# A change to a kernel

A Trainium2 kernel in raw Bass. Each change is traced through the code before it is run; then its result is given, and at the end why.

## The inputs

From the reference program:

~~~python
D_MODEL = 2048
BATCH = 1
SEQ = 512
DEPTH = 1
CHUNK = 64
N_PREV_CHUNKS = 8
BAND = (N_PREV_CHUNKS + 1) * CHUNK
ATTN_HEADS = 8
ATTN_HEAD_DIM = 128
ATTN_WIDTH = ATTN_HEADS * ATTN_HEAD_DIM
REL_CLIP = 128
SSM_WIDTH = D_MODEL // 2
SSM_GROUP = 16
SSM_GROUPS = SSM_WIDTH // SSM_GROUP
SSM_STATE = 64
DT_MIN = 0.001
DT_MAX = 0.1
IN_SPLITS = (ATTN_WIDTH, 2 * ATTN_WIDTH, 3 * ATTN_WIDTH, 3 * ATTN_WIDTH + SSM_WIDTH,
             3 * ATTN_WIDTH + SSM_WIDTH + D_MODEL)
IN_WIDTH = 3 * ATTN_WIDTH + SSM_WIDTH + 2 * D_MODEL
PEER_HEADS = 8
PEER_NKEYS = 128
PEER_EXPERTS = PEER_NKEYS * PEER_NKEYS
PEER_HALF = 128
PEER_QDIM = 2 * PEER_HALF
PEER_TOPK = 16
PEER_BLOCK = 128
PLE_DIM = 256
LN_EPS = 1e-5
kernel_name = "hybrid_chunk_attn_s5_peer_deepnorm"
~~~

The reference program's inputs, by name, type and shape:

~~~text
x: float32 [1, 512, 2048]
p: float32 [1, 1, 512, 256]
ln_in_g: float32 [2048]
ln_in_b: float32 [2048]
w_in: float32 [1, 2048, 8192]
attn_rel_bias: float32 [1, 8, 257]
ssm_lam_re: float32 [1, 64, 64]
ssm_lam_im: float32 [1, 64, 64]
ssm_log_dt: float32 [1, 64]
ssm_b_re: float32 [1, 64, 64, 16]
ssm_b_im: float32 [1, 64, 64, 16]
ssm_c_re: float32 [1, 64, 16, 64]
ssm_c_im: float32 [1, 64, 16, 64]
ssm_d: float32 [1, 64, 16]
w_ssm_glu: float32 [1, 1024, 1024]
w_attn_up: float32 [1, 1024, 2048]
w_ssm_up: float32 [1, 1024, 2048]
w_mix_out: float32 [1, 2048, 2048]
ln1_g: float32 [1, 2048]
ln1_b: float32 [1, 2048]
w_peer_q: float32 [1, 2048, 2048]
peer_sub_keys: float32 [1, 8, 2, 128, 128]
peer_u: float32 [1, 16384, 2048]
peer_v: float32 [1, 16384, 2048]
ple_w_in: float32 [1, 256, 2048]
ple_norm_g: float32 [1, 2048]
ple_w_gate: float32 [1, 2048, 2048]
ln2_g: float32 [1, 2048]
ln2_b: float32 [1, 2048]
~~~

## The kernel

This version passes the check below. Parts that the changes do not touch are left out, as marked.

~~~python
import concourse.bass as bass
import numpy as np
from concourse import mybir
F32 = mybir.dt.float32
F32R = mybir.dt.float32r
U32 = mybir.dt.uint32
ALU = mybir.AluOpType
ACT = mybir.ActivationFunctionType
AX = mybir.AxisListType
P = 128
S = 512
D = 2048
TT = S // P
DC = D // P
HEADS, DH = 8, 128
W2 = 1024
WC = W2 // P
GROUPS, GCH, ST = 64, 16, 64
LC = 8
NC = S // LC
# ... lines 21 to 23 left out
RH, NK, TOPK = 8, 128, 16
# ... lines 25 to 29 left out
SD = TD * P
SB_EARLY = HEADS
PAIRS = SB // 2
LAST_ORDER = ((0, 0), (0, 1), (1, 0), (1, 1), (0, 2), (1, 2))
PICKS = RH * TOPK
TURN_BANKS = 7
# ... lines 36 to 41 stand in the diff
ALPHA = 2.0 ** 0.25
SCALE = DH ** -0.5
SL = 2048
HALF = SL // 2
N_IN = 64
N_GLU = 4
N_UP = 16
N_OUT, N_Q, N_GATE = 16, 16, 16
N_U, N_V = 128, 128
AT_GLU = N_IN
AT_UP = AT_GLU + N_GLU
AT_OUT = AT_UP + N_UP
AT_Q = AT_OUT + N_OUT
# ... lines 55 to 59 left out
BLK_UP = BLK_GLU + 2 * N_GLU
BLK_OUT = BLK_UP + 2 * N_UP
BLK_Q = BLK_OUT + N_OUT
# ... lines 63 to 67 left out
EV_Q = BLK_OUT - BLK_GLU
# ... lines 69 to 92 left out
        last = eng.scalar_tensor_tensor(o_im, ta, -1.0, tb, ALU.mult, ALU.subtract)
    else:
        last = eng.tensor_tensor(o_im, ta, tb, ALU.add)
    eng.drain()
    return last
def build_trunk(nc, x, p_t, vecs, weights, band_ext, lam_re, lam_im, log_dt, b_in, c_in, d_skip,
# ... lines 99 to 105 left out
    def sb(name, shape, at, dt=F32):
# ... lines 107 to 110 left out
    whi = [sb(f"whi{i}", [P, SL], ring_at + 16 * kb + 8 * kb * i, F32R) for i in range(2)]
# ... lines 112 to 115 left out
    y_attn = sb("y_attn", [P, WC, S], c_at)
    y_ssm = sb("y_ssm", [P, WC, S], c_at + 16 * kb)
# ... lines 118 to 142 left out
    y_cs = w("y_cs", [P, LC, NC], 28)
# ... lines 144 to 168 left out
    ya_hi = sb("ya_hi", [P, WC, S], a_at, F32R)
    ya_lo = sb("ya_lo", [P, WC, S], a_at + 16 * kb, F32R)
    y2_hi = sb("y2_hi", [P, WC, S], a_at + 32 * kb, F32R)
    y2_lo = sb("y2_lo", [P, WC, S], a_at + 48 * kb, F32R)
    res = sb("res", [P, TT, D], a_at)
    emb = sb("emb", [P, TT, D], a_at + 32 * kb)
    ys_hi = w("ys_hi", [P, WC, S], 0, F32R)
    ys_lo = w("ys_lo", [P, WC, S], 16, F32R)
# ... lines 177 to 185 left out
    p_sb = w("p_sb", [P, 2, S], 64)
# ... lines 187 to 228 left out
    def block_sb(name, at, dt=F32):
# ... lines 230 to 234 left out
    p_hi = [block_sb(f"p_hi{k}", at[0], F32R) for k, at in enumerate(prod_at)]
    p_lo = [block_sb(f"p_lo{k}", at[1], F32R) for k, at in enumerate(prod_at)]
    p_sum = [block_sb(f"p_sum{k}", at[1]) for k, at in enumerate(prod_at)]
    t_at = [a_at + 48 * kb, a_at, a_at + 16 * kb, a_at + 32 * kb]
    t_hi = [sb(f"t_hi{n}", [P, WC, HN], at, F32R) for n, at in enumerate(t_at)]
    t_lo = [sb(f"t_lo{n}", [P, WC, HN], at + 8 * kb, F32R) for n, at in enumerate(t_at)]
    t_sum = [sb(f"t_sum{n}", [P, WC, HN], at + 8 * kb) for n, at in enumerate(t_at)]
# ... lines 242 to 258 left out
    ps = [nc.alloc_psum_tensor(f"bank{i}", [P, S], F32) for i in range(8)]
    ps_p, ps_s, ps_t, ps_x, ps_y = ps[0:2], ps[2:4], ps[4:6], ps[6], ps[7]
    ps_u = ps[2:4]
    out_banks = [ps[4:8], ps[0:4]]
    gate_banks = [[ps[b] for b in (2, 3, 6, 7)], [ps[b] for b in (0, 1, 4, 5)]]
# ... lines 264 to 269 stand in the diff
    res_d = dram("res_d", [TT, P, D])
    h12_d = dram("h12_d", [2, P, WC, HN])
    gate_d = dram("gate_d", [2 * DC, P, S])
    u_d = dram("u_d", [P, LC, NC])
    k_d = dram("k_d", [GCH, CB_G, (2 * LC - 1) * GCH])
# ... lines 275 to 278 left out
    band_d = dram("band_d", [HEADS, P, 2 * P])
    y_d = dram("y_d", [P, CB_G, NC])
    sem = {}
    def sm(name):
        sem[name] = nc.alloc_semaphore(name)
        return sem[name]
    raw_landed = [sm("raw_landed0"), sm("raw_landed1")]
    hi_made, lo_made, blk_done, evac = sm("hi_made"), sm("lo_made"), sm("blk_done"), sm("evac")
# ... lines 287 to 295 left out
    turn_hi, turn_lo, h0_stored = sm("turn_hi"), sm("turn_lo"), sm("h0_stored")
# ... lines 297 to 301 left out
    bu_done, h_filled, scanned, y_done = sm("bu_done"), sm("h_filled"), sm("scanned"), sm("y_done")
    y_made, y_stored, y_landed = sm("y_made"), sm("y_stored"), sm("y_landed")
    qkv_made, v_turned, v_made = sm("qkv_made"), sm("v_turned"), sm("v_made")
    sc_done, max_made, exp_made, prob_made = sm("sc_done"), sm("max_made"), sm("exp_made"), sm("prob_made")
    pt_done, pt_made, pv_done = sm("pt_done"), sm("pt_made"), sm("pv_done")
    g_stored = [sm("g_stored0"), sm("g_stored1")]
# ... lines 308 to 314 stand in the diff
    keys_landed, emb_g_landed = sm("keys_landed"), sm("emb_g_landed")
    sq_made, ms_ready, rms_ready = sm("sq_made"), sm("ms_ready"), sm("rms_ready")
    picks_made, exps_made, places_made = sm("picks_made"), sm("exps_made"), sm("places_made")
    zeros_made, zeros_laid = sm("zeros_made"), sm("zeros_laid")
    gate_placed = [sm(f"gate_placed{t}") for t in range(TD)]
# ... lines 320 to 323 left out
    branch_made = sm("branch_made")
# ... lines 325 to 353 left out
    with block:
# ... lines 355 to 359 left out
        def _(sp):
            def load_slab(n, slot):
                sp.wait_ge(lo_made, 2 * n + 1)
                sp.dma_start(raw[slot][:, :], weights[bass.ds(n, 1), :, :].rearrange("a p n -> (a p) n")
                             ).then_inc(raw_landed[slot], 16)
# ... lines 365 to 383 left out
            with sp.Fori(0, HEADS) as i:
# ... lines 385 to 387 left out
                for b in range(8):
# ... lines 389 to 391 left out
                    if b == 1:
                        sp.wait_ge(max_made, TT * i + 1)
                        bias = band_d[bass.ds(i, 1)].rearrange("a p n -> (a p) n")
                        sp.dma_start(band[:, 0:192], bias[:, 0:192]).then_inc(band_landed, 16)
                        sp.dma_start(band[64:P, 192:256], bias[64:P, 192:256]).then_inc(band_landed, 16)
                    if b == 2:
                        sp.wait_ge(u_stored, 16 * (i + 1))
                        for s in range(LC):
                            sp.dma_start(u_sc[GCH * s:GCH * (s + 1), :, :],
                                         u_d.rearrange("(g c) s n -> s c g n", c=GCH)[s]).then_inc(u_landed, 16)
                    if b == 4:
                        sp.wait_ge(k_zeroed, 33)
                        sp.wait_ge(k_stored, 32 * (i + 1) + 16)
                        for s in range(LC):
                            sp.dma_start(toep[GCH * s:GCH * (s + 1), :, :],
                                         k_d[:, :, (LC - 1 - s) * GCH:(LC - 1 - s) * GCH + P]
                                         ).then_inc(toep_landed, 16)
                    if b == 7:
                        sp.wait_ge(y_stored, 16 * (i + 1))
                        for g in range(CB_G):
                            sp.dma_start(y_cs[GCH * g:GCH * (g + 1), :, :],
                                         y_d.rearrange("(s c) g n -> g c s n", c=GCH)[g]).then_inc(y_landed, 16)
            def row(j):
                return vecs[j:j + 1, :].rearrange("a d -> (a d)").partition_broadcast(P)
            with sp.Fori(AT_GLU // 2 + 1, AT_UP // 2) as j:
                for s in range(2):
                    load_slab(2 * j + s, s)
            with sp.Fori(AT_UP // 2, AT_OUT // 2) as j:
                for s in range(2):
                    load_slab(2 * j + s, s)
            def load_wide(at, i):
                sp.wait_ge(lo_made, 2 * (at + i) + 1)
# ... lines 424 to 434 stand in the diff
            sp.dma_start(ln_b[:, :], row(3)).then_inc(ln1_landed, 16)
            sp.dma_start(pw_sb[:, :, :], ple_w).then_inc(ple_landed, 16)
            sp.dma_start(p_sb[:, :, :], p_t).then_inc(ple_landed, 16)
            for i in range(N_OUT - 4, N_OUT):
                load_wide(AT_OUT, i)
# ... lines 440 to 443 left out
            sp.wait_ge(pw_evac, 16)
            sp.dma_start(emb_g[:, :], row(4)).then_inc(emb_g_landed, 16)
            sp.dma_start(keys[:, :, :], keys_t).then_inc(keys_landed, 16)
            with sp.Fori(AT_Q // 2 + 1, AT_GATE // 2) as j:
# ... lines 448 to 452 left out
            for j in range(N_GATE // 2):
# ... lines 454 to 458 left out
                for z in range(4):
                    sp.dma_start(gates_d[bass.ds(4 * j + z, 1)].rearrange("a b p t -> p (a b) t"),
                                 zeros[:, :].unsqueeze(1).to_broadcast([P, 4, SD])).then_inc(zeros_laid, 16)
            saves = ([(res_d[t], res[:, t, :], res_stored) for t in range(TT)]
                     + [(h12_d[n], tile[:, 0:WC, HN:].bitcast(F32), h12_stored) for n, tile in enumerate((h1_hi, h1_lo))])
# ... lines 464 to 487 left out
            for n, tile in enumerate((h1_hi, h1_lo)):
                sp.dma_start(tile[:, 0:WC, HN:].bitcast(F32), h12_d[n]).then_inc(h12_back, 16)
# ... lines 490 to 509 left out
            for t in range(TT):
                load_late(4 + t)
                sp.dma_start(res[:, t, :], res_d[t]).then_inc(res_back, 16)
# ... lines 513 to 552 left out
            for nth, t in enumerate(LN2_ORDER):
                sp.wait_ge(h_ready, 2 * TT - pool_count(2) + nth + 1)
                sp.dma_start(out[t * P:(t + 1) * P, :], res[:, t, :]).then_inc(out_stored, 16)
            sp.wait_ge(out_stored, 16 * TT)
            sp.wait_ge(h0_stored, 16 * TT)
        @block.gpsimd
        def _(pool):
# ... lines 560 to 602 left out
            def low_part(j, slot):
                for half in range(2):
                    part = slice(half * HALF, (half + 1) * HALF)
                    pool.wait_ge(hi_made, 4 * j + 2 * slot + half + 1)
                    pool.tensor_tensor(wlo[slot][:, part], raw[slot][:, part],
                                       whi[slot][:, part].bitcast(F32), ALU.subtract).then_inc(lo_made, 1)
# ... lines 609 to 691 left out
        def _(act):
            copy = ACT.Copy
# ... lines 694 to 703 left out
            def turned_hi(t):
                for g in range(4):
                    act.wait_ge(turned, 4 * t + g + 1)
                    act.activation(h1_hi[:, 4 * g:4 * g + 4, t * P:(t + 1) * P],
                                   turn_bank(t, g)[:, :].rearrange("p (c t) -> p c t", c=4), copy).then_inc(turn_hi, 1)
            act.wait_ge(k_zeroed, 1)
            for q in (0, CB_Q):
                act.dma_start(k_d[:, q:q + CB_Q, 0:(LC - 1) * GCH], k_tab[0:GCH, :, 0:(LC - 1) * GCH]
# ... lines 712 to 714 left out
            def first_hi(slot, half):
                act.wait_ge(raw_landed[slot], 16)
                part = slice(half * HALF, (half + 1) * HALF)
                act.activation(whi[slot][:, part], raw[slot][:, part], copy).then_inc(hi_made, 1)
            for t in range(TT):
                std_of(0, t)
                act.wait_ge(rstd_ready, t + 1)
                for part in (slice(0, D),) if t < TD else (slice(512 * n, 512 * (n + 1)) for n in range(4)):
                    act.activation(xt[:, t, part], xt[:, t, part], copy, scale=rstd[:, t:t + 1]).then_inc(x_normed, 1)
                if t == 2:
                    act.wait_ge(b_turned, 1)
                    act.activation(b_cols[:, :], ps[0][:, 0:DC], copy).then_inc(b_cols_made, 1)
                if t == 1:
                    for half in range(2):
                        first_hi(0, half)
            act.wait_ge(b_cols_made, 1)
            for c in range(DC):
                act.wait_ge(x_turned, c + 1)
                act.activation(h0_hi[:, c, :], ps[1 + c % TURN_BANKS][:, :], ACT.Identity, bias=b_cols[:, c:c + 1]
                               ).then_inc(h0_rounded, 1)
                if c in (5, 9):
                    first_hi(1, c // 9)
# ... lines 737 to 743 stand in the diff
                    act.wait_ge(raw_landed[slot], 16 * (4 * i + nxt // 2 + 1))
                    act.wait_ge(blk_done, 8 * i + b + 1)
                    for half in range(2):
                        cols = slice(half * HALF, (half + 1) * HALF)
                        act.activation(whi[slot][:, cols], raw[slot][:, cols], copy).then_inc(hi_made, 1)
                def wait_block(b):
                    act.wait_ge(blk_done, 8 * i + b + 2)
                def step(b):
                    split_next(b)
                    wait_block(b)
                def store_gate(j):
                    act.wait_ge(g_stored[j % 2], 16 * (2 * i + j // 2 + 1))
                    act.activation(g_out[j % 2][:, :], ps_p[j % 2][:, :], copy)
                    act.drain()
                    act.dma_start(gate_d[bass.ds(4 * i + j, 1)].rearrange("a p n -> (a p) n"),
                                  g_out[j % 2][:, :]).then_inc(g_stored[j % 2], 16)
# ... lines 760 to 764 left out
                def s5_out():
                    act.wait_ge(y_done, i + 1)
                    act.activation(y_sc[:, :, :], ps_x[:, :].rearrange("p (g n) -> p g n", n=NC), copy)
                    act.drain()
                    act.dma_start(y_d, y_sc[:, :, :]).then_inc(y_stored, 16)
                if not begins:
                    split_next(0)
                wait_block(0)
                act.wait_ge(bb_made, 1)
                act.activation(u_cs[:, :, :], ps_p[0][:, :].rearrange("p (c s) -> p s c", s=LC), copy)
# ... lines 775 to 777 left out
                act.activation(q_h[:, :], ps_p[1][:, :], copy).then_inc(qkv_made, 1)
# ... lines 779 to 786 left out
                step(2)
                if begins:
                    input_map()
                act.activation(k_h[:, :], ps_p[0][:, :], copy).then_inc(qkv_made, 1)
                act.wait_ge(k_made, i + 1)
                for r in range(2):
                    act.dma_start(k_d[:, r::2, (LC - 1) * GCH:], k_tab[GCH * r:GCH * (r + 1), :, :]
                                  ).then_inc(k_stored, 16)
                act.wait_ge(bu_done, i + 1)
                act.activation(h_st[:, :, :, 1:], ps_s[0][:, :].rearrange("p (r q n) -> p r q n", r=2, q=CB_Q),
                               copy).then_inc(h_filled, 1)
                step(3)
                act.activation(v_h[:, :], ps_p[1][:, :], copy).then_inc(qkv_made, 1)
                step(4)
                store_gate(0)
                split_next(5)
# ... lines 803 to 805 left out
                store_gate(1)
                act.wait_ge(v_turned, i + 1)
                act.activation(v_keys[:, :, :], ps_t[0][:, :].rearrange("p (k n) -> p k n", k=TT),
                               copy).then_inc(v_made, 1)
                split_next(6)
                exps(2)
                exps(3)
                s5_out()
                wait_block(6)
                store_gate(2)
                for t in range(TT):
                    act.wait_ge(pt_done, TT * i + t + 1)
# ... lines 818 to 840 stand in the diff
                act.wait_ge(used_sem, used)
                for half in range(2):
                    part = slice(half * HALF, (half + 1) * HALF)
                    act.activation(whi[slot][:, part], raw[slot][:, part], copy).then_inc(hi_made, 1)
            with act.Fori(0, N_GLU // 2) as j:
                for s in range(2):
                    m = 4 * j + 2 * s
                    next_hi(AT_GLU, j, s, blk_done, BLK_GLU + m)
                    act.wait_ge(glu_made, m + 1)
                    for half in range(2):
                        act.wait_ge(blk_done, BLK_GLU + m + half + 1)
                        act.activation(glu_s[half][:, :], ps_p[half][:, :], ACT.Sigmoid).then_inc(evac, 1)
            def load_gates(d, k):
# ... lines 854 to 860 stand in the diff
                    d = 2 * j + s
                    next_hi(AT_UP, j, s, blk_done, BLK_UP + 2 * d)
                    act.wait_ge(merged, d + 1)
                    if not (last and s == 1):
                        load_gates(d + 1, (s + 1) % 2)
                    act.wait_ge(gates_landed[s], 32 * (j + 1))
                    act.activation(gates[s][:, :, :], gates[s][:, :, :], ACT.Sigmoid).then_inc(sig_made, 1)
# ... lines 868 to 877 stand in the diff
                        o = 2 * j + s
                        next_hi(AT_Q, j, s, blk_done, BLK_Q + o)
                        act.wait_ge(blk_done, BLK_Q + o + 1)
                        act.wait_ge(mt_turned, o + 1)
# ... lines 882 to 894 stand in the diff
            for t in range(TD):
                normalise_1(t)
            for q in range(2):
                embedding_out(q)
            normalise_1(TD)
# ... lines 900 to 903 left out
            def squares(o):
                act.drain()
                act.activation(junk[:, :], emb[:, :, :].rearrange("p t d -> p (t d)")[:, bass.ds(o * 1024, 1024)],
                               ACT.Square, accum_out=sq_sum[:, bass.ds(o, 1)]).then_inc(sq_made, 1)
# ... lines 908 to 911 left out
            def gates_of(g):
                act.wait_ge(blk_done, BLK_GATE + 4 * g + 4)
# ... lines 914 to 916 left out
            for o in range(N_GATE):
                next_hi(AT_GATE, o // 2, o % 2, blk_done, BLK_GATE + o)
# ... lines 919 to 921 left out
            def expert_hi(slot, landed):
                act.wait_ge(raw_landed[slot], 16 * landed)
                for half in range(2):
                    part = slice(half * HALF, (half + 1) * HALF)
                    act.activation(whi[slot][:, part], raw[slot][:, part], copy).then_inc(hi_made, 1)
# ... lines 927 to 933 left out
            def expert_out(j, s, blk, banks):
                act.wait_ge(blk_done, blk + 1)
                act.wait_ge(mt_turned, N_Q + 2)
                act.wait_ge(act_stored[s % 2], 32 * (2 * j + s // 2) + 16)
                act.activation(mt[s % 2][:, :], banks[s % 2][:, :], ACT.Gelu_apprx_tanh).then_inc(evac, 1)
                store_acts(j, s)
            def experts(j, lasts=False):
                for s in range(4):
# ... lines 942 to 944 left out
                    else:
                        act.wait_ge(blk_done, BLK_U + e)
# ... lines 947 to 949 left out
                    if lasts and s < 2:
                        for n in ((2, 1), (3, 0))[s]:
                            act.wait_ge(t_summed, {2: 1, 1: 2, 3: 3, 0: 4}[n])
                            act.activation(t_hi[n][:, :, :], t_sum[n][:, :, :], copy).then_inc(t_rounded, 1)
            def round_product(k, of):
                act.activation(p_hi[k][:, :], of, copy).then_inc(prod_hi, 1)
# ... lines 956 to 964 left out
            def first_products():
                act.wait_ge(blk_done, BLK_U + U_PLAIN - 1)
# ... lines 967 to 970 left out
            def block_out(i, g, h):
                act.wait_ge(outs_added, 14 * g + 7 * h + (21, 20)[i])
                act.wait_ge(act_stored[i], 32 * (U_PLAIN // 2 + 2 * g + h) + 16)
                act.activation(mt[i][:, :], (c_1, c_2)[i][:, :], ACT.Gelu_apprx_tanh).then_inc(e_made, 1)
                store_acts(U_PLAIN // 4 + g, 2 * h + i)
            def fast_pair(g, h, begins=False, ends=False, lays=True):
# ... lines 977 to 982 left out
                act.activation(x1[:, :], bank[0][:, 0:HN], copy).then_inc(x1_made, 1)
                if begins:
                    act.wait_ge(t_made, 4)
                    act.activation(h1_hi[:, 0:WC, HN:], t_hi[0][:, :, :], copy)
                    act.activation(h1_lo[:, 0:WC, HN:], t_lo[0][:, :, :], copy).then_inc(t1_moved, 1)
# ... lines 988 to 1012 left out
            act.wait_ge(blk_done, BLK_U + U_PLAIN)
# ... lines 1014 to 1027 left out
            with act.Fori(0, U_LATE // 4) as j:
                for s in range(4):
                    n = 4 * j + s
                    act.wait_ge(blk_done, BLK_U + U_PLAIN + n)
                    expert_hi((s + 1) % 2, RAW_LATE + 2 * j + (s + 1) // 2 + 1)
                    expert_out(j + SB - U_LATE // 4, s, BLK_U + U_PLAIN + n, ps_p)
            def expert_pair(J, nxt, last):
                for m in range(7 if last else 8):
                    slot = (m + 1) % 2
                    act.wait_ge(raw_landed[slot], 16 * (RAW_V + 4 * J + (m + 1) // 2 + 1))
                    act.wait_ge(v_done, TD * (8 * J + m) + 1)
                    for half in range(2):
                        part = slice(half * HALF, (half + 1) * HALF)
                        act.activation(whi[slot][:, part], raw[slot][:, part], copy).then_inc(hi_made, 1)
                    if last:
                        continue
                    for b in ((0, 1) if m == 0 else (m + 1,) if m < 7 else ()):
                        act.wait_ge(ew_mul, 8 * J + b + 1)
                        act.activation(ew_hi[nxt][b // 4][:, b % 4, :], ew[:, b % 4, :], copy).then_inc(ew_hi_made, 1)
# ... lines 1047 to 1055 left out
        def _(pe):
            def block_of(bank, slot, n, rhs_hi, rhs_lo, chunk_ready=None, by_dve=None):
                if by_dve is not None:
                    pe.wait_ge(dve_lo_made, by_dve + 1)
                for half in range(2):
                    if by_dve is None:
                        pe.wait_ge(lo_made, 2 * n + half + 4)
# ... lines 1063 to 1070 left out
                last.then_inc(blk_done, 1)
# ... lines 1072 to 1083 left out
            def merged_ready(c):
                if c == 0:
                    pe.wait_ge(merged, DC - 2 + 1)
                elif c >= DC - 2:
                    pe.wait_ge(merged, c + 2)
            def wide_group(at, g, banks, left_hi, left_lo, ready=None, by_tile=False):
                for i in range(4):
                    pe.wait_ge(lo_made, 2 * (at + 4 * g + i) + 5)
                    hi, lo = (tile[i % 2][:, :].rearrange("p (s c n) -> p c s n", s=4, c=4) for tile in (whi, wlo))
# ... lines 1093 to 1098 left out
                    if by_tile and i == 3:
                        for t in range(TT):
                            for c in range(4):
                                last = chunk(t, c)
                            last.then_inc(tile_done if t < TD else blk_done, 1)
                    else:
# ... lines 1105 to 1109 left out
                        last.then_inc(blk_done, 1)
# ... lines 1111 to 1114 left out
            def first_block():
# ... lines 1116 to 1127 left out
                last.then_inc(blk_done, 1)
            pe.wait_ge(ident_made, 1)
            for t in range(TT):
                if t == 1:
                    pe.wait_ge(b_rows_landed, 16)
                    pe.transpose(ps[0][:, 0:DC], b_rows[:, :], ident[0:DC, 0:DC]).then_inc(b_turned, 1)
# ... lines 1134 to 1139 left out
            def head(i, begins, follows):
# ... lines 1141 to 1201 left out
                last.then_inc(y_done, 1)
# ... lines 1203 to 1215 left out
                last.then_inc(pv_done, 1)
                if follows:
                    blk(8)
            head(0, True, True)
            with pe.Fori(1, HEADS - 1) as i:
                head(i, False, True)
            head(HEADS - 1, False, False)
            def two_blocks(n, slot, blk, rhs, pieces=False):
                for half in range(2):
                    pe.wait_ge(lo_made, 2 * n + half + 4)
                    pe.wait_ge(evac, blk - BLK_GLU + half + 1)
# ... lines 1227 to 1245 stand in the diff
            for g in range(4):
                pe.wait_ge(out_added, 4 * g + 4)
                if g == 1:
                    pe.wait_ge(evac, EV_Q + 2)
                wide_group(AT_OUT, g, out_banks[g % 2], m_hi, m_lo, merged_ready if g == 0 else None, g == 3)
            pe.wait_ge(out_added, 8 + 12)
# ... lines 1252 to 1261 stand in the diff
                    turn(PLE_TURNS.index(q))
            def query(o, s, ready=None):
                pe.wait_ge(evac, EV_Q + o + 1)
                block_of(ps_p[s], s, AT_Q + o, h1_hi, h1_lo, ready)
            def key_scores(o, s):
# ... lines 1267 to 1269 left out
                for t in range(TT):
                    last = pe.matmul(ps_t[s][:, t * P:(t + 1) * P], mt[s][:, t * P:(t + 1) * P],
                                     keys[:, bass.ds(o, 1), :].rearrange("p a n -> p (a n)"), start=True, stop=True)
                last.then_inc(mt_turned, 1)
            query(0, 0, turned_ready)
            with pe.Fori(0, DC // 2 - 1) as j:
# ... lines 1276 to 1282 left out
            pe.wait_ge(pw_evac, 16)
            with pe.Fori(0, 2) as j:
# ... lines 1285 to 1298 left out
            def product(region, k, right):
                hi, lo = right
# ... lines 1301 to 1337 left out
            def expert_pair(J, now, last):
                pe.wait_ge(ew_made, 8 * (J + 1) + 1)
                for c in range(4):
# ... lines 1341 to 1343 left out
                    for k, t in LAST_ORDER if last and c == 3 else in_turn:
# ... lines 1345 to 1349 left out
                        hi, lo = ew_hi[now][k], ew_lo[now][k]
                        for b in range(4):
                            rows = slice(t * P, (t + 1) * P)
                            part = slice(b * 512, (b + 1) * 512)
# ... lines 1354 to 1364 left out
        def _(dve):
            def tt(o, a, b, op):
                return dve.tensor_tensor(o, a, b, op)
# ... lines 1368 to 1387 left out
            def turned_lo():
                for t in range(TT):
                    for g in range(4):
                        dve.wait_ge(turn_hi, 4 * t + g + 1)
                        part = slice(4 * g, 4 * g + 4), slice(t * P, (t + 1) * P)
                        tt(h1_lo[:, part[0], part[1]], turn_bank(t, g)[:, :].rearrange("p (c t) -> p c t", c=4),
                           h1_hi[:, part[0], part[1]].bitcast(F32), ALU.subtract).then_inc(turn_lo, 1)
# ... lines 1395 to 1452 left out
            for c in range(DC):
                dve.wait_ge(h0_rounded, c + 1)
                stt(h0_lo[:, c, :], ps[1 + c % TURN_BANKS][:, :], b_cols[:, c:c + 1], h0_hi[:, c, :].bitcast(F32), ALU.add,
                    ALU.subtract).then_inc(h0_made, 1)
# ... lines 1457 to 1475 left out
            with dve.Fori(0, HEADS) as i:
                dve.wait_ge(pv_done, i + 1)
# ... lines 1478 to 1527 left out
                for r in range(2):
                    rows = slice(ST * r, ST * (r + 1))
# ... lines 1530 to 1554 left out
                                      ALU.mult).then_inc(prob_made, 1)
                bias_and_max(0)
                bias_and_max(1)
                divide(0)
                divide(1)
                bias_and_max(2)
# ... lines 1561 to 1571 stand in the diff
                return tt(lo, src, hi.bitcast(F32), ALU.subtract)
            with dve.Fori(0, WC // 2) as j:
                for s in range(2):
                    m = 2 * j + s
                    dve.wait_ge(evac, m + 3)
                    at = bass.ds(m, 1)
                    y3 = glu_y[:, :].unsqueeze(1)
                    tt(y3, y_ssm[:, at, :], glu_s[s][:, :].unsqueeze(1), ALU.mult)
                    dve.drain()
                    split(y3, y2_hi[:, at, :], y2_lo[:, at, :]).then_inc(glu_made, 1)
                    dve.drain()
            with dve.Fori(0, DC // 2) as j:
                for s in range(2):
                    d = 2 * j + s
                    dve.wait_ge(sig_made, d + 1)
                    dve.wait_ge(blk_done, BLK_UP + 2 * d + 1)
                    tt(up_a[:, :], ps_p[0][:, :], gates[s][:, 0, :], ALU.mult).then_inc(evac, 1)
                    dve.wait_ge(blk_done, BLK_UP + 2 * d + 2)
                    tt(up_s[:, :], ps_p[1][:, :], gates[s][:, 1, :], ALU.mult).then_inc(evac, 1)
                    dve.drain()
                    tt(up_m[:, :], up_a[:, :], up_s[:, :], ALU.add)
                    dve.drain()
# ... lines 1594 to 1602 stand in the diff
                part = res[:, t, 512 * g:512 * (g + 1)]
                dve.scalar_tensor_tensor(part, part, ALPHA, out_banks[g % 2][t][:, :], ALU.mult,
                                         ALU.add).then_inc(out_added, 1)
            for g in range(3):
                dve.wait_ge(blk_done, BLK_OUT + 4 * g + 4)
                for t in range(TT):
                    out_tile(g, t)
                dve.drain()
                for t in range(TT):
                    quarter(res, t, g)
            for t in range(TT):
                if t < TD:
                    dve.wait_ge(tile_done, t + 1)
                else:
                    dve.wait_ge(blk_done, BLK_OUT + N_OUT)
                out_tile(3, t)
                dve.drain()
                quarter(res, t, 3)
# ... lines 1621 to 1624 left out
                if t == 2:
                    dve.wait_ge(ln1_landed, 32)
                    gain(res, ln_g, 1, 0)
            bias(res, ln_b, 0)
            scale(1, TD)
            for t in range(1, TT):
                gain(res, ln_g, 1, t)
                bias(res, ln_b, t)
# ... lines 1633 to 1650 left out
            def best_keys(first, end):
                with dve.Fori(first, end) as j:
                    for s in range(2):
# ... lines 1654 to 1658 left out
                        at = bass.ds(o, 1)
# ... lines 1660 to 1677 left out
            def embed(g, t):
                dve.wait_ge(gate_read, 8 + 4 * g + t + 1)
                at, add = bass.ds(g * 512, 512), emb_add[:, :, :].rearrange("p t n -> p (t n)").unsqueeze(1)
                tt(add, gate_s[t][:, :].unsqueeze(1), emb[:, t:t + 1, at], ALU.mult).then_inc(gate_used, 1)
# ... lines 1682 to 1684 left out
            def head_picks(j, embed):
# ... lines 1686 to 1698 left out
                at = bass.ds(j * TOPK, TOPK)
# ... lines 1700 to 1716 left out
            with dve.Fori(0, RH) as j:
                at, one, two = bass.ds(j * TOPK, TOPK), bass.ds(2 * j, 1), bass.ds(2 * j + 1, 1)
# ... lines 1719 to 1753 left out
            def weighted_lo(nxt, p):
                hi, lo = ew_hi[nxt][p // 4], ew_lo[nxt][p // 4]
                tt(lo[:, p % 4, :], ew[:, p % 4, :], hi[:, p % 4, :].bitcast(F32), ALU.subtract).then_inc(ew_made, 1)
            def low_part_of(n, slot):
                dve.wait_ge(hi_made, HI_LATE + 2 * n + 2)
                tt(wlo[slot][:, :], raw[slot][:, :], whi[slot][:, :].bitcast(F32), ALU.subtract).then_inc(dve_lo_made, 1)
# ... lines 1760 to 1788 left out
            tt(s_1, s_1, b_11[1], ALU.subtract).then_inc(t_summed, 1)
            dve.drain()
            for nth, n in enumerate((2, 1, 3, 0)):
                dve.wait_ge(t_rounded, nth + 1)
                tt(t_lo[n][:, :, :], t_sum[n][:, :, :], t_hi[n][:, :, :].bitcast(F32), ALU.subtract).then_inc(t_made, 1)
            HI_ORDER = (0, 2, 1, 3, 4, 5, 6)
            def product_lo(k, g, h):
# ... lines 1796 to 1799 left out
                tt(p_lo[k][:, :], of, p_hi[k][:, :].bitcast(F32), ALU.subtract).then_inc(prod_lo, 1)
            def sums_2_1(g, h):
# ... lines 1802 to 1805 left out
                tt(p_sum[2][:, :], a11, a21, ALU.subtract).then_inc(summed, 1)
                dve.drain()
                tt(p_sum[1][:, :], a22, p_sum[2][:, :], ALU.subtract).then_inc(summed, 1)
                dve.drain()
            def sums_3_6(g, h):
# ... lines 1811 to 1813 left out
                tt(a21, a12, p_sum[1][:, :], ALU.subtract).then_inc(summed, 1)
# ... lines 1815 to 1857 left out
            dve.wait_ge(blk_done, BLK_U + U_PLAIN - 1)
# ... lines 1859 to 1863 left out
            dve.wait_ge(blk_done, BLK_U + U_PLAIN)
# ... lines 1865 to 1882 left out
            def evacuate(J, c, t, done):
                dve.wait_ge(v_done, TD * (8 * J + 2 * c) + done + 1)
                part = res[:, t, c * 512:(c + 1) * 512]
                tt(part, part, ps[4 * ((c + 1) % 2) + t][:, :], ALU.add).then_inc(v_added, 1)
            def pick_weights(J):
                dve.wait_ge(act_landed, 128 * (J + 1))
                at = slice(8 * J, 8 * J + 8) if isinstance(J, int) else bass.ds(8 * J, 8)
# ... lines 1890 to 1927 left out
            J = PAIRS - 1
# ... lines 1929 to 2015 left out
~~~

## The check

Each version is built for the chip and then run in the instruction-level simulator with its race detector on. The run must end, and the outputs must be finite and agree with the reference within bounds. A version can fail by a data race, a semaphore race, a deadlock, NaN or inf, wrong values, a read of memory that it has not written, or a refusal by the build. The simulator fills memory that was never written with NaN and refuses most reads of bytes that still belong to an earlier tile.

## Change 1, to the kernel above

~~~diff
--- before.py
+++ after.py
@@ -36,6 +36,7 @@
 PLE_TURNS = (7, 11, 13, 14)
 ROWS = 4
 PLE = 256
+GLU_ORDER = (0, 4, 5, 1, 6, 7, 2, 3)
 LN2_ORDER = (TD,) + tuple(range(TD))
 POOL_TILES = ((), (), ())
 EPS = 1e-5
@@ -264,6 +265,8 @@
     def turn_bank(t, g):
         return ps[(4 * t + g) % 6]
     ps_pt = [ps_t[0], ps_t[1], ps_s[0], ps_s[1]]
+    def ple_bank(q):
+        return ps[4 + q % 4] if q < 8 else ps[6 + q % 2]
     def dram(name, shape):
         return nc.dram_tensor(name, shape, F32, kind="Internal").ap()
     h0_d = dram("h0_d", [TT, P, D])
@@ -308,7 +311,8 @@
     band_laid = sm("band_laid")
     split_hi_made, split_lo_made, glu_made = sm("split_hi_made"), sm("split_lo_made"), sm("glu_made")
     gates_landed = [sm("gates_landed0"), sm("gates_landed1")]
-    sig_made, merged, res_landed = sm("sig_made"), sm("merged"), sm("res_landed")
+    sig_made, merged = sm("sig_made"), sm("merged")
+    res_landed = [sm("res_landed0"), sm("res_landed1")]
     mt_turned, mt_used = sm("mt_turned"), sm("mt_used")
     tile_done, out_added, gate_read, gate_used = sm("tile_done"), sm("out_added"), sm("gate_read"), sm("gate_used")
     ple_landed, ln1_landed, pw_done, pw_evac = sm("ple_landed"), sm("ln1_landed"), sm("pw_done"), sm("pw_evac")
@@ -424,11 +428,11 @@
                 sp.dma_start(raw[i % 2][:, :].rearrange("p (s n) -> p s n", s=4),
                              weights[at + i // 4 * 4:at + i // 4 * 4 + 4, :, i % 4 * 512:(i % 4 + 1) * 512
                                      ].rearrange("s p n -> p s n")).then_inc(raw_landed[i % 2], 16)
-            for i in range(2):
+            for i in range(3):
                 load_wide(AT_OUT, i)
             sp.wait_ge(merged, DC + 1)
             sp.dma_start(b_ln_in[:, :], row(1)).then_inc(ln_in_landed, 16)
-            for i in range(2, N_OUT - 4):
+            for i in range(3, N_OUT - 4):
                 load_wide(AT_OUT, i)
             sp.wait_ge(h_ready, TT)
             sp.dma_start(ln_g[:, :], row(2)).then_inc(ln1_landed, 16)
@@ -737,7 +741,9 @@
             act.wait_ge(x_normed, TD + 4)
             for t in range(TT):
                 act.dma_start(h0_d[t], xt[:, t, :]).then_inc(h0_stored, 16)
-            def head(i, begins):
+            def ssm_hi(c):
+                act.activation(ys_hi[:, c, :], y_ssm[:, c, :], copy).then_inc(split_hi_made, 1)
+            def head(i, begins, ends=False):
                 def split_next(b):
                     nxt = b + 1
                     slot = nxt % 2
@@ -818,23 +824,40 @@
                     act.activation(prob_t[:, 0:t + 1, t * P:(t + 1) * P],
                                    ps_pt[t][:, 0:(t + 1) * P].rearrange("p (k n) -> p k n", n=P),
                                    copy).then_inc(pt_made, 1)
-                step(7)
-                store_gate(3)
-                act.wait_ge(y_landed, 128 * (i + 1))
-                act.wait_ge(h0_stored, 16 * TT)
-                act.activation(y_ssm[:, bass.ds(i, 1), :].rearrange("p o (c s) -> p (o s) c", s=LC),
-                               y_cs[:, :, :], ACT.Gelu_apprx_tanh).then_inc(branch_made, 1)
-                act.wait_ge(pv_done, i + 2)
+                def ssm_gelu():
+                    act.wait_ge(y_landed, 128 * (i + 1))
+                    act.wait_ge(h0_stored, 16 * TT)
+                    act.activation(y_ssm[:, bass.ds(i, 1), :].rearrange("p o (c s) -> p (o s) c", s=LC),
+                                   y_cs[:, :, :], ACT.Gelu_apprx_tanh).then_inc(branch_made, 1)
+                if ends:
+                    split_next(7)
+                    for c in GLU_ORDER[0:2]:
+                        ssm_hi(c)
+                    ssm_gelu()
+                    act.drain()
+                    for c in GLU_ORDER[2:4]:
+                        ssm_hi(c)
+                    wait_block(7)
+                    store_gate(3)
+                    for c in GLU_ORDER[4:7]:
+                        ssm_hi(c)
+                    act.wait_ge(pv_done, i + 2)
+                    ssm_hi(GLU_ORDER[7])
+                else:
+                    step(7)
+                    store_gate(3)
+                    ssm_gelu()
+                    act.wait_ge(pv_done, i + 2)
                 act.activation(y_attn[:, bass.ds(i, 1), :], ps_y[:, :].unsqueeze(1), copy).then_inc(branch_made, 1)
             head(0, True)
-            with act.Fori(1, HEADS) as i:
+            with act.Fori(1, HEADS - 1) as i:
                 head(i, False)
+            head(HEADS - 1, False, True)
             act.wait_ge(g_stored[0], 16 * (2 * HEADS + 1))
             act.wait_ge(g_stored[1], 16 * (2 * HEADS + 1))
             act.wait_ge(branch_made, 2 * HEADS)
-            for hi, y in ((ys_hi, y_ssm), (ya_hi, y_attn)):
-                for c in range(0, WC, 2):
-                    act.activation(hi[:, c:c + 2, :], y[:, c:c + 2, :], copy).then_inc(split_hi_made, 1)
+            for c in range(0, WC, 2):
+                act.activation(ya_hi[:, c:c + 2, :], y_attn[:, c:c + 2, :], copy).then_inc(split_hi_made, 1)
             def next_hi(at, j, s, used_sem, used):
                 slot = (s + 1) % 2
                 act.wait_ge(raw_landed[slot], 16 * (at // 2 + j + 1 + s))
@@ -854,7 +877,7 @@
                 for h in range(2):
                     act.dma_start(gates[k][:, h, :], gate_d[bass.ds(d + DC * h, 1)].rearrange("a p n -> (a p) n")
                                   ).then_inc(gates_landed[k], 16)
-            act.wait_ge(split_lo_made, WC)
+            act.wait_ge(split_lo_made, WC + WC // 2)
             load_gates(0, 0)
             def up_pair(j, last):
                 for s in range(2):
@@ -868,10 +891,6 @@
             with act.Fori(0, DC // 2 - 1) as j:
                 up_pair(j, False)
             up_pair(DC // 2 - 1, True)
-            act.wait_ge(blk_done, BLK_OUT)
-            act.wait_ge(h0_stored, 16 * TT)
-            for t in range(TT):
-                act.dma_start(res[:, t, :], h0_d[t]).then_inc(res_landed, 16)
             def queries(start, end, more=None):
                 with act.Fori(start, end) as j:
                     for s in range(2):
@@ -882,13 +901,18 @@
                         act.activation(mt[s][:, :], ps_p[s][:, :], copy).then_inc(evac, 1)
                         if more is not None:
                             more(o)
-            with act.Fori(0, N_OUT // 2) as j:
+            for s in range(2):
+                next_hi(AT_OUT, 0, s, blk_done, BLK_OUT + s)
+                act.wait_ge(h0_stored, 16 * TT)
+                for t in (2 * s, 2 * s + 1):
+                    act.dma_start(res[:, t, :], h0_d[t]).then_inc(res_landed[s], 16)
+            with act.Fori(1, N_OUT // 2) as j:
                 for s in range(2):
                     next_hi(AT_OUT, j, s, blk_done, BLK_OUT + 2 * j + s)
             def embedding_out(q):
                 t, c = q // 4, q % 4
                 act.wait_ge(pw_done, q + 1)
-                act.activation(emb[:, t, c * 512:(c + 1) * 512], ps[6 + q % 2][:, :], copy).then_inc(pw_evac, 1)
+                act.activation(emb[:, t, c * 512:(c + 1) * 512], ple_bank(q)[:, :], copy).then_inc(pw_evac, 1)
             def normalise_1(t):
                 std_of(1, t)
                 normalise(res, 1, t)
@@ -1227,19 +1251,19 @@
                     if not pieces and half == 1:
                         pe.wait_ge(glu_made, WC + 1)
                     hi, lo = rhs[half]
-                    for c in range(WC):
-                        if pieces and c % 2 == 0:
-                            pe.wait_ge(split_lo_made, c // 2 + 1)
+                    for n_th, c in enumerate(GLU_ORDER if pieces else range(WC)):
+                        if pieces:
+                            pe.wait_ge(split_lo_made, n_th + 1)
                         part = slice(half * HALF + c * P, half * HALF + (c + 1) * P)
-                        pe.matmul(ps_p[half][:, :], whi[slot][:, part], hi[:, c, :], start=c == 0, stop=False)
+                        pe.matmul(ps_p[half][:, :], whi[slot][:, part], hi[:, c, :], start=n_th == 0, stop=False)
                         pe.matmul(ps_p[half][:, :], whi[slot][:, part], lo[:, c, :], start=False, stop=False)
                         last = pe.matmul(ps_p[half][:, :], wlo[slot][:, part], hi[:, c, :], start=False,
-                                         stop=c == WC - 1)
+                                         stop=n_th == WC - 1)
                     last.then_inc(blk_done, 1)
             with pe.Fori(0, N_GLU // 2) as j:
                 for s in range(2):
                     two_blocks(AT_GLU + 2 * j + s, s, BLK_GLU + 4 * j + 2 * s, [(ys_hi, ys_lo)] * 2, True)
-            pe.wait_ge(split_lo_made, WC)
+            pe.wait_ge(split_lo_made, WC + WC // 2)
             with pe.Fori(0, DC // 2) as j:
                 for s in range(2):
                     two_blocks(AT_UP + 2 * j + s, s, BLK_UP + 4 * j + 2 * s, [(ya_hi, ya_lo), (y2_hi, y2_lo)])
@@ -1252,10 +1276,10 @@
             pe.wait_ge(ple_landed, 32)
             for q in range(16):
                 t, c = q // 4, q % 4
-                if q >= 2:
-                    pe.wait_ge(pw_evac, q - 1)
+                if q >= 4:
+                    pe.wait_ge(pw_evac, q - 3 if q < 8 else q - 1)
                 for k in range(2):
-                    last = pe.matmul(ps[6 + q % 2][:, :], p_sb[:, k, t * P:(t + 1) * P],
+                    last = pe.matmul(ple_bank(q)[:, :], p_sb[:, k, t * P:(t + 1) * P],
                                      pw_sb[:, k, c * 512:(c + 1) * 512], start=k == 0, stop=k == 1)
                 last.then_inc(pw_done, 1)
                 if q in PLE_TURNS:
@@ -1561,11 +1585,20 @@
                 bias_and_max(3)
                 divide(2)
                 divide(3)
-            for n, (y, hi, lo) in enumerate(((y_ssm, ys_hi, ys_lo), (y_attn, ya_hi, ya_lo))):
-                for c in range(0, WC, 2):
-                    dve.wait_ge(split_hi_made, n * WC // 2 + c // 2 + 1)
-                    tt(lo[:, c:c + 2, :], y[:, c:c + 2, :], hi[:, c:c + 2, :].bitcast(F32),
-                       ALU.subtract).then_inc(split_lo_made, 1)
+            dve.wait_ge(y_done, HEADS)
+            for n_th, c in enumerate(GLU_ORDER):
+                if c == 5:
+                    dve.wait_ge(y_landed, 128 * HEADS)
+                elif c in (1, 2):
+                    dve.wait_ge(g_stored[c - 1], 16 * (2 * HEADS + 1))
+                elif c == 6:
+                    dve.wait_ge(branch_made, 2 * HEADS - 1)
+                dve.wait_ge(split_hi_made, n_th + 1)
+                tt(ys_lo[:, c, :], y_ssm[:, c, :], ys_hi[:, c, :].bitcast(F32), ALU.subtract).then_inc(split_lo_made, 1)
+            for n_th in range(WC // 2):
+                at = slice(2 * n_th, 2 * n_th + 2)
+                dve.wait_ge(split_hi_made, WC + n_th + 1)
+                tt(ya_lo[:, at, :], y_attn[:, at, :], ya_hi[:, at, :].bitcast(F32), ALU.subtract).then_inc(split_lo_made, 1)
             def split(src, hi, lo):
                 dve.tensor_copy(hi, src)
                 dve.drain()
@@ -1594,9 +1627,9 @@
                     at = bass.ds(d, 1)
                     split(up_m[:, :].unsqueeze(1), m_hi[:, at, :], m_lo[:, at, :]).then_inc(merged, 1)
                     dve.drain()
-            dve.wait_ge(res_landed, 16 * TT)
             dve.wait_ge(ln_in_landed, 32)
             for t in range(TT):
+                dve.wait_ge(res_landed[t // 2], 32)
                 bias(res, b_ln_in, t)
             dve.drain()
             def out_tile(g, t):
~~~

### Trace

1. Hunks, in order.
- `GLU_ORDER` is new: 0,4,5,1,6,7,2,3.
- `ple_bank(q)` is new: ps[4..7] for q<8, then ps[6..7].
- `res_landed` becomes two semaphores.
- SP: three wide slabs, not two, go before `wait_ge(merged, DC + 1)`.
- ACT: `ssm_hi(c)` and an `ends` branch in `head`. The last head is peeled and the ys_hi split moves into it. Only four ya_hi pairs follow.
- ACT: the `load_gates` wait becomes 12.
- ACT: the res loads move behind two peeled `next_hi(AT_OUT, ...)` calls.
- ACT: `embedding_out` reads `ple_bank(q)`.
- PE: GLU chunks run in `GLU_ORDER` with a wait per chunk. The wait before the UP blocks becomes 12.
- PE: the PLE waits and banks change.
- DVE: eight single ys_lo chunks with extra waits, then four ya_lo pairs. `res_landed` is waited for per pair of tiles.

2. Split counts. ACT gives split_hi_made 2+2+3+1 = 8 in the last head, then 4: 12. DVE waits 1..8 for ys, then `WC + n_th + 1` = 9..12, and gives split_lo_made 12. PE waits 1..8 in GLU and 12 before UP; `load_gates` waits for 12. ACT order 0,4 | 5,1 | 6,7,2 | 3 equals DVE order. Each semaphore has one incrementing engine in the printed lines, so a prefix count names definite chunks.

3. Are the y_ssm chunks written before `ssm_hi` reads them? Chunks 0,4,5,1,6,2,3 come from heads 0..6, with drains between (`s5_out`, `store_gate`). Chunk 7 comes from this head's `ssm_gelu()`, followed by `act.drain()`. Chunk 7 is the sixth of the order, after the drain. Closed.

4. ys_lo memory: base w 16 KiB, 2 KiB per chunk. Chunk 6 is w 28..30, exactly `y_cs = w("y_cs", [P, LC, NC], 28)`, which is 8*64*4 = 2 KiB. Its last reader is the gelu of head 7. DVE waits `branch_made, 2 * HEADS - 1` = 15. Each head gives gelu then y_attn, so the 15th increment is that gelu. The SP write of y_cs precedes the gelu through `y_landed, 128*(i+1)`. Closed.

5. The other DVE guards. Chunk 5 waits for y_landed 1024 = 8 heads * 8 DMAs * 16, a total that needs every DMA; the store of y_sc has finished before those loads start. Chunks 1 and 2 wait for g_stored[0] and g_stored[1] at 16*17. `store_gate` waits 16 on its first trip, so each starts at 16, and sixteen stores reach 272. Placements of y_sc and g_out are left out; the guards fit w 26 and w 18/20. Chunks 0,4,7,3 rest on `dve.wait_ge(y_done, HEADS)`, the split order and unseen addresses.

6. Can these waits block in a ring? Chunk 1 is fourth on DVE and needs store_gate(2), issued before `split_next(7)`. Chunk 6 needs the gelu, which needs y_landed, which follows s5_out and SP. Chunk 2 is seventh and needs the store of `store_gate(3)`, which ACT issues after wait_block(7). PE reaches block 7 without any split. Chunk 3 needs pv_done 9, and pv needs prob_made and pt_made, both already issued. No ring.

7. ys_hi memory: w 0..16, written while head 7 is still running. Readers still live are pv (prob_t, v_keys). Only chunk 3 (w 6..8) is held behind `pv_done, i + 2`. The addresses of prob_t and v_keys are left out, so this overlap cannot be tested.

8. PSUM: does PE's GLU start overwrite ps_p before `store_gate` has read it? Half 0 writes ps_p[0], last read by store_gate(2). That read is ahead of ssm_hi(0) on ACT with a drain, and PE's first matmul waits for split_lo_made 1, which follows it. Half 1 writes ps_p[1], last read by store_gate(3). Half 0 has already required split_lo_made 8, hence split_hi_made 8, which is after store_gate(3). Ordered in both cases.

9. Accumulation flags: `start=n_th == 0` and `stop=n_th == WC - 1` follow the new order, so chunk 0 starts and chunk 3 stops. whi is sliced by c with hi[:, c], so pairs match.

10. ya_hi overlays a_at after the same three waits as before (both g_stored and branch_made 16). branch_made 16 comes after pv_done 9, and PE's blocks lie before that. y_attn writes are covered by the same 16.

11. SP slab 2 waits lo_made 2*(AT_OUT+2)+1, that is, the low part of slab AT_OUT+0. That needs ACT's hi in up_pair(7), s=1, at blk_done BLK_UP+30. It does not depend on merged 17, and ACT issues that hi before its `merged, d + 1` wait. No ring, and b_ln_in still lands after merged.

12. res loads. `next_hi(AT_OUT, 0, 0)` waits for blk_done BLK_OUT, all UP blocks, so readers of ya_hi and ya_lo are finished before res tiles 0,1 (ya_hi) and later 2,3 (ya_lo) are overwritten. s=1 waits for slab AT_OUT+2, loaded by step 11, and BLK_OUT+1. Can the first OUT block finish without DVE's res? PE waits for out_added 4 at g=0. The sequence 4,8,12 with the same banks at g and g+2 implies 8 initial increments, as `8 + 12` confirms. No res dependency appears, so tiles 2,3 do arrive. The h0_stored wait stays. The Fori resumes at 1 and covers the rest once.

13. Each res_landed gets two DMAs, 32, and DVE waits `res_landed[t // 2], 32`. Full totals only, so no partial count can satisfy it. All four tiles are covered.

14. PLE banks. `out_added, 20` means groups 0..2 have been read, so ps[4:8] is free; group 3 is in ps[0:4].
- q=4..7 wait for 1..4: the same bank's q-4 has been evacuated.
- q=8 (ps6, earlier q=6) waits for 7.
- q=9 (ps7, earlier q=7) waits for 8.
- q=15 waits for 14, so q=13 is read.
- Turn 0 after q=7 uses banks 0..3.
- Turn 1 after q=11 uses 4,5,0,1. The last PLE readers of 4 and 5 are q=4,5, and q=11 waited for pw_evac 10.
- Turns 2 and 3 use 2..5 and 0..3, none of them 6 or 7.
ACT reads `ple_bank(q)` with the same function. Closed. ACT's read of ps4..7 does not meet DVE's `out_tile(3, t)` in ps0..3, so no bank is shared between them.

15. Operands: ssm_hi is an SBUF to SBUF activation into F32R, like the former split, and the DVE subtract uses the same bitcast. `head(HEADS - 1, ...)` passes an int, as head(0) does.

16. Weighing. Counts, rings, banks and the seen overlay all close. The riskiest new access is the early ys_lo/ys_hi write into live head-7 scratch. For y_cs it is closed by `dve.wait_ge(branch_made, 2 * HEADS - 1)`; for the ys_hi chunks written before pv_done it rests on unseen addresses. If something fails, a data race there would be met first. The forecast is a pass.

Verdict before the run: it passes the check (chance of passing: 80 in 100).

### Result

The version passed the check. It also gave the right result on a Trainium2 chip.

## Why change 1 passed

A near version failed with a semaphore race:

~~~text
SemaphoreRace: DVE (I-12932) waits for semaphore $177 res_landed >= 32, which can be met by Activation (I-4288) (incremented it to 16), Activation (I-4289) (incremented it to 32) and also by Activation (I-4295) (incremented it to 48), Activation (I-4296) (incremented it to 64): on hardware the wait may pass after either.
~~~

From that version to this one:

~~~diff
--- before.py
+++ after.py
@@ -312,5 +312,6 @@
     split_hi_made, split_lo_made, glu_made = sm("split_hi_made"), sm("split_lo_made"), sm("glu_made")
     gates_landed = [sm("gates_landed0"), sm("gates_landed1")]
-    sig_made, merged, res_landed = sm("sig_made"), sm("merged"), sm("res_landed")
+    sig_made, merged = sm("sig_made"), sm("merged")
+    res_landed = [sm("res_landed0"), sm("res_landed1")]
     mt_turned, mt_used = sm("mt_turned"), sm("mt_used")
     tile_done, out_added, gate_read, gate_used = sm("tile_done"), sm("out_added"), sm("gate_read"), sm("gate_used")
@@ -905,5 +906,5 @@
                 act.wait_ge(h0_stored, 16 * TT)
                 for t in (2 * s, 2 * s + 1):
-                    act.dma_start(res[:, t, :], h0_d[t]).then_inc(res_landed, 16)
+                    act.dma_start(res[:, t, :], h0_d[t]).then_inc(res_landed[s], 16)
             with act.Fori(1, N_OUT // 2) as j:
                 for s in range(2):
@@ -1629,5 +1630,5 @@
             dve.wait_ge(ln_in_landed, 32)
             for t in range(TT):
-                dve.wait_ge(res_landed, 32 * (t // 2 + 1))
+                dve.wait_ge(res_landed[t // 2], 32)
                 bias(res, b_ln_in, t)
             dve.drain()
~~~

The riskiest place is the split of the `res` loads. Two DMAs are issued for s = 0 and two for s = 1, and between them ACT waits only in `next_hi(AT_OUT, 0, s, blk_done, BLK_OUT + s)` and for `h0_stored`. Neither of these waits for the first pair to land, so all four can be in flight.

In the near version all four increment one `res_landed`, and DVE waits for 32 before tiles 0 and 1. The message says that wait can be met by I-4288 and I-4289 (to 16 and 32), and also by I-4295 and I-4296 (to 48 and 64). By the code these are likely tiles 0, 1 and tiles 2, 3. `bias(res, b_ln_in, t)` could then start on a tile that has not landed.

Here `.then_inc(res_landed[s], 16)` and `dve.wait_ge(res_landed[t // 2], 32)` give each pair its own semaphore. Its only increments are 16 + 16 = 32, so the wait needs both DMAs complete. The message states the rule. The Trainium skill's page "DMA: Bandwidth & Descriptors" says the same: DMAs in flight that share a semaphore can fill each other's counts, and only full totals mean landed.

The old single wait for `16 * TT` = 64, the total of all four, was safe on one semaphore.

The trace in hindsight. The forecast was right. Step 13 decided it: two DMAs per semaphore and a wait for the full 32. It did not set out the shared-semaphore alternative, but its reason is the one that holds. Step 12 correctly placed the loads after `BLK_OUT` and `BLK_OUT + 1`. The recount of steps 2, 4, 5, 11, 12 and 14 agrees: 12 splits, 28 to 30 KiB, 1024 and 272, slab AT_OUT+0, 8 initial increments, `pw_evac` 7 for q = 8. Steps 5 and 7 rested on left-out addresses of `y_sc`, `g_out`, `prob_t` and `v_keys`. The pass under the race detector settles step 7's doubt for the simulator; the chip run shows only a right result.

To carry over. When DMA loads counted by one semaphore are split so that a consumer waits for the first part, check whether the later DMAs' increments are ordered after that wait or after the increments that it counts. If they are ordered after neither, a partial total is no proof, and each part needs such an order or its own semaphore waited to its full total.
